# Adaptive-norm layer with RG-LRU, retention mixer and top-two grouped mixture of experts

A Trainium2 kernel in raw Bass, and a series of changes to it. Each change is traced through the code, then its result is given.

The kernel runs one layer over 512 prompt tokens and 64 sample tokens as five tiles: modulated norms, a convolution with RG-LRU, a four-head retention mixer, an output projection, and a routed mixture of 16 experts. Sync streams weight pieces through the nine slots of `ring`, PE multiplies into eight PSUM banks, ACT and DVE evacuate and transform, and Pool and ACT issue most of the other transfers. `arena` is one SBUF block whose regions are reused from phase to phase. DVE sets `over` when some expert has more than 128 tokens; then every engine but Pool takes a dense loop over all experts, and otherwise tokens are gathered into slots, processed per expert, stored to `slots_dram` and gathered back. Explicit semaphores, each counted up from zero, order all engines and transfers.

## The inputs

The reference program's inputs, by name, type and shape:

~~~text
x_prompt: float32 [1, 512, 1024]
x_sample: float32 [8, 8, 1024]
state_conv: float32 [1, 8, 3, 512]
state_lru: float32 [1, 8, 512]
state_ret: float32 [1, 8, 4, 128, 128]
c_prompt: float32 [1, 1024]
c_sample: float32 [8, 1024]
w_mod: float32 [1, 1024, 6144]
b_mod: float32 [1, 6144]
norm_pre_mix: float32 [1, 1024]
norm_post_mix: float32 [1, 1024]
norm_pre_ffn: float32 [1, 1024]
norm_post_ffn: float32 [1, 1024]
w_in: float32 [1, 1024, 3072]
conv_w: float32 [1, 4, 512]
conv_b: float32 [1, 512]
w_rgate: float32 [1, 8, 64, 64]
b_rgate: float32 [1, 8, 64]
w_igate: float32 [1, 8, 64, 64]
b_igate: float32 [1, 8, 64]
lru_lambda: float32 [1, 512]
ret_gn_w: float32 [1, 512]
w_out: float32 [1, 1024, 1024]
w_router_group: float32 [1, 1024, 4]
b_router_group: float32 [1, 4]
w_router_expert: float32 [1, 1024, 16]
b_router_expert: float32 [1, 16]
w_exp_gate: float32 [1, 16, 1024, 256]
w_exp_up: float32 [1, 16, 1024, 256]
w_exp_down: float32 [1, 16, 256, 1024]
~~~

## The kernel

This version passes the check below. Parts that the changes do not touch are left out, as marked.

~~~python
import math
from contextlib import ExitStack
import numpy as np
import concourse.bass as bass
from concourse import mybir
ALU = mybir.AluOpType
ACT = mybir.ActivationFunctionType
AX = mybir.AxisListType
F32 = mybir.dt.float32
F16 = mybir.dt.float16
I32 = mybir.dt.int32
U32 = mybir.dt.uint32
P = 128
D = 1024
SEQ = 512
DB, DT = 8, 8
NS = DB * DT
NTOK = SEQ + NS
KT = D // P
DL = 512
MT = DL // P
CONVW = 4
NH = 4
DK = 128
PAST = 4096
NE = 16
NG = 4
EPG = 4
FE = 256
FT = FE // P
NORM_EPS = 1e-6
GN_EPS = 1e-5
TILES = SEQ // P + 1
SROWS = NS
XRW = 3 + SEQ + DB * (3 + DT)
NMOD = 3
SLOTS = 9
CAPACITY = P
AHEAD = 3
SLOT = 2048
LOG_G = [math.log1p(-(2.0 ** (-5.0 - h))) for h in range(NH)]
GAMMA_CHUNK = [math.exp(P * g) for g in LOG_G]
GAMMA_STEP = [math.exp(DT * g) for g in LOG_G]
C_ID = 0
C_MP = C_ID + P
C_MS = C_MP + P
C_COS = C_MS + NS
C_SIN = C_COS + TILES * 64
C_DQ = C_SIN + TILES * 64
C_DK = C_DQ + 2 * NH
C_BM = C_DK + 2 * NH
C_REV = C_BM + DB
C_TRI = C_REV + NG
C_IOTA = C_TRI + P
C_TOK = C_IOTA + P
C_VALID = C_TOK + TILES
C_BASE = C_VALID + TILES
NCONST = C_BASE + NE
def rows(t):
    return P if t < TILES - 1 else SROWS
# ... lines 61 to 90 left out
def weight_pieces():
    out = [("mod", 0, k) for k in range(KT)]
    out += [("in", 0, 0), ("in", 0, 1)] + [("mod", 1, k) for k in range(KT)]
    out += [("in", 1, 0), ("in", 1, 1)] + [("mod", 2, k) for k in range(KT)]
    out += [("in", c, h) for c in range(2, 6) for h in range(2)]
    out += [("out", n, h) for n in range(2) for h in range(2)]
    for e in range(NE):
        out += [("wg", e, 0), ("wu", e, 0), ("wd", e, 0)]
    return out
def used_up(piece):
    kind, a, b = piece
    if kind == "mod":
        return {0: 0, 1: 10, 2: 30}[a] + b
    if kind == "in":
        return {0: 15.5, 1: 35.5}.get(a, 50 + a)
    if kind == "out":
        return 60
    return 70 + a + (1.5 if kind == "wd" else 0)
# ... lines 109 to 119 left out
def build(nc, x_prompt, x_sample, state_conv, state_lru, state_ret, c_prompt, c_sample, w_mod, b_mod,
# ... lines 121 to 126 left out
    with ExitStack() as ctx:
        def sb(name, shape, dt=F32):
            return ctx.enter_context(nc.sbuf_tensor(name, shape, dt))
        def sem(name):
            return ctx.enter_context(nc.semaphore(name))
        mod_rows_dram = nc.dram_tensor("mod_rows_dram", (1 + DB, 6 * D), F32, kind="Internal").ap()
        u2_dram = nc.dram_tensor("u2_dram", (NTOK, D), F32, kind="Internal").ap()
        slots_dram = nc.dram_tensor("slots_dram", (NE * P, D), F32, kind="Internal").ap()
        bank = [ctx.enter_context(nc.psum_tensor(f"bank{i}", [P, 512], F32)) for i in range(8)]
# ... lines 136 to 165 left out
        arena = sb("arena", [P, 14336])
        def region(at, *dims):
            v = arena[:, at:at + int(np.prod(dims))]
            if len(dims) == 2:
                v = v.rearrange("p (a b) -> p a b", b=dims[1])
            return v
        xn = region(0, TILES, D)
        bm = region(5120, NMOD, 512)
        nm = region(6656, NMOD, 512)
        crow = hy[0:32, 0:2, :].rearrange("p a b -> p (a b)")[:, 0:D]
        par = hy[0:8, 2, 0:DL]
        srow = hy[0:32, 3, 0:DL]
        xr = [region(8192 + i * XRW, XRW) for i in range(2)]
        xc = [region(9408 + i * NTOK, NTOK) for i in range(2)]
        ge = [region(10560 + i * NTOK, NTOK) for i in range(2)]
        R, I, Q = (region(11712 + i * NTOK, NTOK) for i in range(3))
        A = region(13440, NTOK)
        Z = ge[1]
        qs, ks, tB, tS, kr1, vv1, gg1, kr0, vv0, gg0, qr, S, qT, kT, sm, ob = (
            region(i * 512, 512) for i in range(16))
        kr, vv, gg = [kr0, kr1], [vv0, vv1], [gg0, gg1]
        s0 = [region(0, DB, DK), region(1024, DB, DK)]
        vblk = region(2048, DB, DK)
        tab = {n: region(8192 + i * D, D)
               for i, n in enumerate(("g1p", "g1s", "a2p", "a2s", "s2p", "s2s"))}
        tab["g2p"], tab["g2s"] = tab["a2p"], tab["a2s"]
        t1 = region(3072, D)
        u2 = [region(4096, D), region(5120, D)]
        junk = region(6144, D)
        Y = region(0, TILES, D)
        hb = [region(5120 + i * FE, FE) for i in range(2)]
        hg = [region(5632 + i * FE, FE) for i in range(2)]
        hT = [region(6144 + i * FE, FE) for i in range(2)]
        xg = [region(i * D, D) for i in range(2)]
        xgT = [region(2048 + i * D, KT, P) for i in range(2)]
        eo = [region(6656 + i * D, D) for i in range(2)]
        hit = [arena[:, 8704 + i * 320:8704 + (i + 1) * 320].bitcast(F16)
               .rearrange("p (t s) -> p t s", s=P) for i in range(2)]
        og = [[region(5120 + (2 * i + k) * D, D) for k in range(2)] for i in range(2)]
        yj = region(9216, D)
        gx = rtb[:, 0:25].rearrange("p (t g) -> p t g", g=5)
        rtop, rtmp, rm1, rm2 = (rtb[:, 25 + 5 * i:30 + 5 * i] for i in range(4))
        rgrp, rsel, rin, rin2, roh1, roh2 = (
            rtb[:, 48 + 20 * i:68 + 20 * i].rearrange("p (t g) -> p t g", g=NG) for i in range(6))
        oh = [region(13200 + i * TILES * NE, TILES, NE) for i in range(2)]
        rank, rank1, place = (region(13200 + i * TILES * NE, TILES, NE) for i in range(2, 5))
        count1 = region(13600, 1)
        gcol = region(13640, TILES, 1)
        slotf = region(13616, TILES)
        ident = con[:, C_ID:C_ID + P]
        cosv = con[:, C_COS:C_COS + TILES * 64].rearrange("p (t d) -> p t d", d=64)
# ... lines 217 to 219 left out
        stT = rowsT[:, 288:416].rearrange("p (m r) -> p m r", r=32)
        s_c = sem("s_c")
        s_zero = sem("s_zero")
        s_x = sem("s_x")
        s_con = sem("s_con")
        s_par = sem("s_par")
        s_bm = sem("s_bm")
        s_wg = sem("s_wg")
# ... lines 228 to 288 left out
        s_u2Te = sem("s_u2Te")
        s_rtr = sem("s_rtr")
        s_lg = sem("s_lg")
        s_gexp = sem("s_gexp")
        s_gin = sem("s_gin")
        s_gates = sem("s_gates")
        s_u2st = [sem("s_u2st0"), sem("s_u2st1")]
        s_half = sem("s_half")
        s_rsel = sem("s_rsel")
        s_rank = sem("s_rank")
        s_over = sem("s_over")
        s_hit = sem("s_hit")
        s_tokn = sem("s_tokn")
# ... lines 302 to 310 left out
        s_hte = sem("s_hte")
        s_down = sem("s_down")
        s_eoa = sem("s_eoa")
        s_eod = sem("s_eod")
        s_ost = [sem("s_ost0"), sem("s_ost1")]
        s_place = sem("s_place")
        s_og = [sem("s_og0"), sem("s_og1")]
        s_f = sem("s_f")
        s_fw = sem("s_fw")
        s_h1 = sem("s_h1")
        s_h1e = sem("s_h1e")
        s_h2 = sem("s_h2")
        s_hTp = sem("s_hTp")
        s_hTe = sem("s_hTe")
        s_dn = sem("s_dn")
        s_y = sem("s_y")
        s_fsq = sem("s_fsq")
        s_g2 = sem("s_g2")
# ... lines 329 to 365 left out
        def weights(eng, piece):
            eng.wait_ge(landed[slot[piece]], 16 * nth[piece])
            return ring[:, slot[piece], :]
        def spread(eng, parts, done):
            for name, k in parts:
                eng.dma_start(tab[name + "p"], mod_rows_dram[0:1, k * D:(k + 1) * D]
                              .to_broadcast([P, D])).then_inc(done, 16)
                for b in range(DB):
                    eng.dma_start(tab[name + "s"][b * DT:(b + 1) * DT, :],
                                  mod_rows_dram[1 + b:2 + b, k * D:(k + 1) * D]
                                  .to_broadcast([DT, D])).then_inc(done, 16)
        block = ctx.enter_context(nc.Block())
        def overflow(eng):
            eng.wait_ge(s_over, 1)
            return eng.value_load(over[0:1, 0:1], min_val=0, max_val=1) > 0
        @block.sync
        def _(sp):
            def load(p):
                kind, a, b = p
                if before[p] is not None:
                    sp.wait_ge(*used[before[p]])
                dst = ring[:, slot[p], :]
                if kind == "mod":
                    src = w_mod[0, b * P:(b + 1) * P, a * 2048:(a + 1) * 2048]
                elif kind in ("in", "out"):
                    w = w_in if kind == "in" else w_out
                    src = w[0, b * 4 * P:(b + 1) * 4 * P, a * 512:(a + 1) * 512].rearrange(
                        "(k p) n -> p k n", p=P)
                    dst = dst.rearrange("p (k n) -> p k n", n=512)
                elif kind == "wd":
                    src = w_exp_down[0, a].rearrange("(k p) n -> p k n", p=P)
                    dst = dst.rearrange("p (k n) -> p k n", n=D)
                else:
                    w = w_exp_gate if kind == "wg" else w_exp_up
                    src = w[0, a].rearrange("(k p) n -> p k n", p=P)
                    dst = dst.rearrange("p (k n) -> p k n", n=FE)
                sp.dma_start(dst, src).then_inc(landed[slot[p]], 16)
            for p in weight_pieces():
                if p not in late:
                    load(p)
            with sp.If(overflow(sp)):
                for p in early:
                    sp.wait_ge(landed[slot[p]], 16 * nth[p])
                with sp.Fori(0, NE) as e:
                    sp.wait_ge(s_y, e * TILES + 1)
                    for j, (w, n) in enumerate(((w_exp_gate, FE), (w_exp_up, FE), (w_exp_down, D))):
                        sp.dma_start(ring[:, j, :].rearrange("p (k n) -> p k n", n=n),
                                     w[0, bass.ds(e, 1)].rearrange("a (k p) n -> p (a k) n", p=P))\
                            .then_inc(s_fw, 16)
            with sp.Else():
                for p in late:
                    load(p)
        @block.gpsimd
        def _(pool):
            pool.memset(hy[0:32, 0:2, :], 0.0).then_inc(s_zero, 1)
            pool.memset(ss[:], 1.0).then_inc(s_zero, 1)
            pool.memset(eps[:, 0:1], NORM_EPS).then_inc(s_zero, 1)
            pool.memset(eps[:, 1:2], GN_EPS).then_inc(s_zero, 1)
            for i in range(2):
                pool.memset(xr[i][:, 0:3], 0.0).then_inc(s_zero, 1)
            pool.wait_ge(s_zero, 6)
            pool.memset(nm[0:64, 0, :], 1.0).then_inc(s_zero, 1)
            pool.wait_ge(s_zero, 7)
            pool.memset(nm[64:128, 1, :], 1.0).then_inc(s_zero, 1)
            pool.wait_ge(s_zero, 1)
            pool.dma_start(crow[0:1, :], c_prompt).then_inc(s_c, 16)
            pool.dma_start(crow[1:1 + DB, :], c_sample).then_inc(s_c, 16)
            for r in range(CONVW):
                pool.dma_start(par[r:r + 1, :], conv_w[0, r:r + 1, :]).then_inc(s_par, 16)
            pool.dma_start(par[4:5, :], conv_b).then_inc(s_par, 16)
            pool.dma_start(par[5:6, :], b_rgate.rearrange("a n k -> a (n k)")).then_inc(s_par, 16)
            pool.dma_start(par[6:7, :], b_igate.rearrange("a n k -> a (n k)")).then_inc(s_par, 16)
            pool.dma_start(par[7:8, :], lru_lambda).then_inc(s_par, 16)
            pool.dma_start(srow[0:24, :], state_conv.rearrange("a b w c -> (a b w) c"))\
                .then_inc(s_par, 16)
            pool.dma_start(srow[24:32, :], state_lru[0]).then_inc(s_par, 16)
            for j in range(4):
                pool.dma_start(bm[32 * j:32 * j + 32, :, :],
                               b_mod.rearrange("a (g j n) -> a g j n", g=NMOD, j=4)[:, :, j, :]
                               .to_broadcast([32, NMOD, 512])).then_inc(s_bm, 16)
            for gq, j0, w in ((0, 2, norm_pre_mix), (1, 0, norm_post_mix), (2, 0, norm_pre_ffn),
                              (2, 2, norm_post_ffn)):
# ... lines 448 to 462 left out
            for gq in (1, 2):
                pool.wait_ge(s_modrow, gq + 1)
                for j in range(4):
                    c0 = gq * 2048 + j * 512
                    pool.dma_start(mod_rows_dram[:, c0:c0 + 512], bm[32 * j:32 * j + 1 + DB, gq, :])\
                        .then_inc(s_modst, 16)
            pool.wait_ge(s_modst, 16 * 8)
# ... lines 470 to 482 left out
            for h in range(NH):
# ... lines 484 to 495 left out
                pool.tensor_tensor(
                    out=vblk[0:NS], in0=vv[0][0:NS, None, h * DK:(h + 1) * DK].to_broadcast([NS, DB, DK]),
                    in1=con[0:NS, C_BM:C_BM + DB].unsqueeze(2).to_broadcast([NS, DB, DK]),
                    op=ALU.mult).then_inc(s_vblk, 1)
                if h >= 1:
                    pool.wait_ge(s_snew, 2 * h)
                    pool.dma_start(ret_sample[0, :, h - 1].rearrange("b k e -> k b e"),
                                   s0[(h - 1) % 2]).then_inc(s_ssto, 16)
            pool.wait_ge(s_snew, 2 * NH)
            pool.dma_start(ret_sample[0, :, NH - 1].rearrange("b k e -> k b e"),
                           s0[(NH - 1) % 2]).then_inc(s_ssto, 16)
            pool.wait_ge(s_u2, TILES)
            spread(pool, (("g2", 5),), s_g2)
            for k in range(2):
                pool.wait_ge(s_u2st[k], 16 * ((TILES + 1 - k) // 2))
            with pool.If(overflow(pool)):
                pool.nop()
            with pool.Else():
                for e in range(NE):
                    pool.wait_ge(s_idx, e + 1)
                    if e >= 2:
                        pool.wait_ge(s_xgT, e - 1)
                    pool.indirect_dma_start(
                        out=xg[e % 2], out_offset=None, in_=u2_dram,
                        in_offset=bass.IndirectOffsetOnAxis(ap=slot_tok[:, e:e + 1], axis=0))\
                        .then_inc(s_xg[e % 2], 16)
                pool.wait_ge(s_place, 1)
                for k in range(2):
                    pool.wait_ge(s_ost[k], 16 * NE // 2)
                for t in range(TILES):
                    n = rows(t)
                    if t >= 2:
                        pool.wait_ge(s_f, t - 1)
                    for k in range(2):
                        pool.indirect_dma_start(
                            out=og[t % 2][k][0:n], out_offset=None, in_=slots_dram,
                            in_offset=bass.IndirectOffsetOnAxis(ap=tok_slot[0:n, k, t:t + 1],
                                                                axis=0))\
                            .then_inc(s_og[t % 2], 16)
            pool.wait_ge(s_store, 16 * 5)
            pool.wait_ge(s_ssto, 16 * NH)
        @block.tensor
        def _(pe):
            def mm(out, lhsT, rhs, first, last):
                return nc.tensor.matmul(out, lhsT, rhs, start=first, stop=last)
            def turn(out, src):
                return nc.tensor.transpose(out, src, ident[0:src.shape[0], 0:src.shape[0]])
            pe.wait_ge(s_con, 16)
            pe.wait_ge(s_silu, 1)
            pe.wait_ge(s_par, 16 * 10)
            for k in range(KT):
                turn(bank[0][:, 32 * k:32 * k + 32], crow[:, k * P:(k + 1) * P])
            for m in range(MT):
                turn(bank[0][:, 256 + 8 * m:264 + 8 * m], par[:, m * P:(m + 1) * P])
            for m in range(MT):
                last = turn(bank[0][:, 288 + 32 * m:320 + 32 * m], srow[:, m * P:(m + 1) * P])
            last.then_inc(s_setupT, 1)
            def turn_x(k, b):
                for t in range(TILES - 1):
                    last = turn(bank[b][:, t * P:(t + 1) * P], xn[:, t, k * P:(k + 1) * P])
                last.then_inc(s_uTp, 1)
            pe.wait_ge(s_xn, TILES)
            for k in range(7):
                turn_x(k, k + 1)
            def mod_step(gq, k, b):
                w = weights(pe, ("mod", gq, k))
                for j in range(4):
                    last = mm(bank[b][32 * j:32 * j + 32, :], cT[:, k, :],
                              w[:, j * 512:(j + 1) * 512], k == 0, k == KT - 1)
                last.then_inc(s_mod, 1)
# ... lines 566 to 569 left out
            for q in range(4):
                last = turn(bank[0][:, q * P:(q + 1) * P], bm[:, 0, q * P:(q + 1) * P])
            last.then_inc(s_modTp, 1)
            pe.wait_ge(s_uTa, 1)
# ... lines 574 to 665 left out
            def scores(t):
                n = rows(t)
                pe.wait_ge(s_qkTe, t + 1)
                if t >= 1:
                    pe.wait_ge(s_sm, t)
                for h in range(NH):
                    last = mm(bank[6][0:n, h * n:(h + 1) * n], kT[:, h * P:h * P + n],
                              qT[:, h * P:h * P + n], True, True)
                last.then_inc(s_sc, 1)
# ... lines 675 to 692 left out
            def turn_out(t):
                n = rows(t)
                pe.wait_ge(s_ob, t + 1)
                for h in range(NH):
                    last = turn(bank[4][:, h * P:h * P + n], ob[0:n, h * P:(h + 1) * P])
                last.then_inc(s_obT, 1)
# ... lines 699 to 753 left out
            def turn_u2(t):
# ... lines 755 to 760 left out
                for hf in range(2):
                    for k in range(4):
                        last = turn(bank[4 + hf][:, k * P:k * P + n],
                                    u2[t % 2][0:n, (4 * hf + k) * P:(4 * hf + k + 1) * P])
                    last.then_inc(s_u2T, 1)
# ... lines 766 to 793 left out
            with pe.If(overflow(pe)):
                wg = ring[:, 0, :].rearrange("p (k n) -> p k n", n=FE)
                wu = ring[:, 1, :].rearrange("p (k n) -> p k n", n=FE)
                wd = ring[:, 2, :].rearrange("p (k n) -> p k n", n=D)
                with pe.Fori(0, NE) as e:
                    pe.wait_ge(s_fw, (e + 1) * 48)
                    for t in range(TILES):
                        n = rows(t)
                        pe.wait_ge(s_h2, e * TILES + t + 1)
                        for j, w in enumerate((wg, wu)):
                            for k in range(KT):
                                last = mm(bank[0][0:n, j * FE:(j + 1) * FE],
                                          uT[:, k, t * P:t * P + n], w[:, k, :], k == 0,
                                          k == KT - 1)
                        last.then_inc(s_h1, 1)
                        pe.wait_ge(s_h2, e * TILES + t + 2)
                        for k in range(FT):
                            last = turn(bank[2][:, k * P:(k + 1) * P],
                                        hg[0][:, k * P:(k + 1) * P])
                        last.then_inc(s_hTp, 1)
                        pe.wait_ge(s_hTe, e * TILES + t + 1)
                        pe.wait_ge(s_y, e * TILES + t + 1)
                        for c in range(2):
                            for k in range(FT):
                                last = mm(bank[4 + c][0:n, :], hT[0][:, k * P:k * P + n],
                                          wd[:, k, c * 512:(c + 1) * 512], k == 0, k == FT - 1)
                        last.then_inc(s_dn, 1)
            with pe.Else():
                def slot_tokens(e):
                    pe.wait_ge(s_hit, e + 1)
                    if e >= 1:
                        pe.wait_ge(s_idx, e)
                    for t in range(TILES):
                        last = mm(bank[7][:, 128:129], hit[e % 2][:, t, :], tok[:, t:t + 1],
                                  t == 0, t == TILES - 1)
                    last.then_inc(s_tokn, 1)
                def turn_input(e):
                    pe.wait_ge(s_xg[e % 2], 16 * (e // 2 + 1))
                    if e >= 1:
                        pe.wait_ge(s_xgTa, e)
                        pe.wait_ge(s_xgTd, e)
                    for k in range(KT):
                        last = turn(bank[2 + k // 4][:, (k % 4) * P:(k % 4 + 1) * P],
                                    xg[e % 2][:, k * P:(k + 1) * P])
                    last.then_inc(s_xgT, 1)
# ... lines 839 to 850 left out
                def turn_hidden(e):
                    pe.wait_ge(s_hm, e + 1)
                    if e >= 1:
                        pe.wait_ge(s_hte, e)
                    for k in range(FT):
                        last = turn(bank[6][:, k * P:(k + 1) * P], hg[e % 2][:, k * P:(k + 1) * P])
                    last.then_inc(s_ht, 1)
                def expert_out(e):
# ... lines 859 to 882 left out
        def _(act):
            def f(out, src, func, done, **kw):
                return nc.scalar.activation(out, src, func, **kw).then_inc(done, 1)
# ... lines 886 to 889 left out
            act.dma_start(con[:], consts).then_inc(s_con, 16)
            act.wait_ge(s_c, 32)
            f(crow, crow, ACT.Silu, s_silu)
            act.wait_ge(s_zero, 4)
            act.wait_ge(s_x, 32)
            for t in range(TILES):
# ... lines 896 to 979 left out
            def take_qkT(t):
                n = rows(t)
                act.wait_ge(s_qkT, t + 1)
                if t:
                    act.wait_ge(s_o, t)
                for dst, b in ((qT, 4), (kT, 5)):
                    f(dst.rearrange("p (h i) -> p h i", i=P)[:, :, 0:n],
                      bank[b][:].rearrange("p (h i) -> p h i", i=P)[:, :, 0:n], ACT.Copy,
                      s_act if b == 4 else s_qkTe)
            def take_obT(t):
                n = rows(t)
                act.wait_ge(s_obT, t + 1)
                f(outbT[:, :, t * P:t * P + n],
                  bank[4][:].rearrange("p (h i) -> p h i", i=P)[:, :, 0:n], ACT.Copy, s_obTe)
            def deviation(t):
                n = rows(t)
                act.wait_ge(s_var, t + 1)
                f(grs[0:n], gmv[0:n, :, 1], ACT.Sqrt, s_dev, bias=eps[0:n, 1:2])
            act.wait_ge(s_modst, 16 * 8)
            for t in range(TILES + 1):
                for c in range(4):
                    if t < TILES:
                        take(t, c)
                    if t and c == 0:
                        take_qkT(t - 1)
                    if t == TILES and c == 2:
                        act.wait_ge(s_cross, NH)
                        f(sm[:, 0:NH * NS], bank[7][:, 0:NH * NS], ACT.Copy, s_oTe)
                    if t and c == 3:
                        deviation(t - 1)
                        take_obT(t - 1)
            def square_m(t):
                n = rows(t)
                act.wait_ge(s_out, t + 1)
                for c in range(2):
                    f(junk[0:n, c * 512:(c + 1) * 512], bank[2 * (t % 2) + c][0:n], ACT.Square,
                      s_msq, accum_out=ss[0:n, 1, t, c:c + 1])
                act.wait_ge(s_msq, 2 * t + 2)
                f(ss[0:n, 1, t, 1:2], ss[0:n, 1, t, 1:2], ACT.Identity, s_msum, scale=1.0 / D,
                  bias=eps[0:n, 0:1])
                act.wait_ge(s_msum, t + 1)
                f(ss[0:n, 1, t, 0:1], ss[0:n, 1, t, 0:1], ACT.Sqrt, s_mrms, scale=1.0 / D,
                  bias=ss[0:n, 1, t, 1:2])
            def square_x(t):
                n = rows(t)
                act.wait_ge(s_x1, t + 1)
                f(junk[0:n], x[0:n, t], ACT.Square, s_xsq, accum_out=ss[0:n, 2, t, 0:1])
                act.wait_ge(s_xsq, t + 1)
                f(ss[0:n, 2, t, 0:1], ss[0:n, 2, t, 0:1], ACT.Sqrt, s_x1rms, scale=1.0 / D,
                  bias=eps[0:n, 0:1])
            def take_u2T(t):
                n = rows(t)
                for hf in range(2):
                    act.wait_ge(s_u2T, 2 * t + hf + 1)
                    f(uT[:, 4 * hf:4 * hf + 4, t * P:t * P + n],
                      bank[4 + hf][:].rearrange("p (k i) -> p k i", i=P)[:, :, 0:n], ACT.Copy,
                      s_u2Te)
            for t in range(TILES + 1):
                if t < TILES:
                    square_m(t)
                    square_x(t)
                    act.wait_ge(s_u2, t + 1)
                    act.dma_start(u2_dram[t * P:t * P + rows(t), :], u2[t % 2][0:rows(t)])\
                        .then_inc(s_u2st[t % 2], 16)
                if t:
                    take_u2T(t - 1)
            act.wait_ge(s_gin, 1)
            f(gx[:, :, 0:NG], gx[:, :, 0:NG], ACT.Exp, s_gexp)
            act.wait_ge(s_gin, 2)
            f(gx[:, :, 4:5], gx[:, :, 4:5], ACT.Exp, s_gexp)
            for k in range(2):
                act.wait_ge(s_u2st[k], 16 * ((TILES + 1 - k) // 2))
            with act.If(overflow(act)):
                with act.Fori(0, NE) as e:
                    for t in range(TILES):
                        n = rows(t)
                        act.wait_ge(s_h1, e * TILES + t + 1)
                        f(hb[0][0:n], bank[0][0:n, 0:FE], ACT.Silu, s_h1e)
                        act.wait_ge(s_hTp, e * TILES + t + 2)
                        act.wait_ge(s_dn, e * TILES + t + 1)
                        f(hT[0].rearrange("p (k i) -> p k i", i=P)[:, :, 0:n],
                          bank[2][:, 0:FE].rearrange("p (k i) -> p k i", i=P)[:, :, 0:n],
                          ACT.Copy, s_hTe)
            with act.Else():
                def take_input(e):
                    act.wait_ge(s_xgT, e + 1)
                    if e >= 2:
                        act.wait_ge(s_in, e - 1)
                    f(xgT[e % 2][:, 0:4, :].rearrange("p k i -> p (k i)"), bank[2][:], ACT.Copy,
                      s_xgTa)
                def take_out(e):
                    act.wait_ge(s_down, e + 1)
                    if e >= 2:
                        act.wait_ge(s_ost[e % 2], 16 * (e // 2))
                    f(eo[e % 2][:, 0:512], bank[4][:], ACT.Copy, s_eoa)
                def store_out(e):
                    act.wait_ge(s_eoa, e + 1)
                    act.wait_ge(s_eod, e + 1)
                    act.dma_start(slots_dram[e * P:(e + 1) * P, :], eo[e % 2])\
                        .then_inc(s_ost[e % 2], 16)
                take_input(0)
# ... lines 1081 to 1097 left out
            def store_y(t):
                act.wait_ge(s_fin, t + 1)
                dst = (y_prompt[0, t * P:(t + 1) * P, :] if t < TILES - 1
                       else y_sample.rearrange("b t d -> (b t) d"))
                act.dma_start(dst, x[0:rows(t), t, :]).then_inc(s_yout, 16)
            for t in range(TILES):
                n = rows(t)
                act.wait_ge(s_f, t + 1)
                if t:
                    act.wait_ge(s_fsq, t)
# ... lines 1108 to 1116 left out
        def _(dve):
            v = nc.vector
            count = [0]
            def link(ins):
                count[0] += 1
                ins.then_inc(s_vec, 1)
                dve.wait_ge(s_vec, count[0])
# ... lines 1124 to 1149 left out
            def mod_rows(gq, b):
                if gq == 0:
                    dve.wait_ge(s_bm, 16 * 12)
                    dve.wait_ge(s_zero, 8)
                    link(v.tensor_scalar(bm[64:128, 0, :], bm[64:128, 0, :], 1.0, None, ALU.add))
                    link(v.tensor_scalar(bm[0:64, 2, :], bm[0:64, 2, :], 1.0, None, ALU.add))
                dve.wait_ge(s_mod, KT * (gq + 1))
                link(v.tensor_tensor(out=bm[:, gq], in0=bank[b][:], in1=bm[:, gq], op=ALU.add))
                v.tensor_tensor(out=bm[:, gq], in0=bm[:, gq], in1=nm[:, gq], op=ALU.mult)\
                    .then_inc(s_modrow, 1)
# ... lines 1160 to 1180 left out
            def conv(m):
# ... lines 1182 to 1194 left out
                for j in range(1, CONVW):
# ... lines 1196 to 1198 left out
                    last = v.scalar_tensor_tensor(out=osm, in0=smp[:, :, j:j + DT],
                                                  scalar=parT[:, m, j:j + 1], in1=osm,
                                                  op0=ALU.mult, op1=ALU.add)
                    link(last) if j < CONVW - 1 else last.then_inc(s_conv, 1)
            def rg_lru(m):
                dve.wait_ge(s_sig, 2 * m + 2)
# ... lines 1205 to 1226 left out
            def gated(m):
                dve.wait_ge(s_yge, m + 1)
                dve.wait_ge(s_h, m + 1)
                v.tensor_tensor(out=hy[:, m], in0=hy[:, m], in1=ge[m % 2], op=ALU.mult)\
                    .then_inc(s_hy, 1)
# ... lines 1232 to 1312 left out
            def gate_weight(t):
                n = rows(t)
                dve.wait_ge(s_pe, 4 * t + 4)
                dve.wait_ge(s_misc, 16 * 5)
                v.tensor_tensor(out=gg[t % 2][0:n], in0=gg[t % 2][0:n], in1=gnw[0:n], op=ALU.mult)\
                    .then_inc(s_gg, 1)
            def sample_states():
                for h in range(NH):
                    dve.wait_ge(s_cross, h + 1)
                    for n in range(2):
                        part = s0[h % 2][:, 4 * n:4 * n + 4, :].rearrange("p b e -> p (b e)")
                        dve.wait_ge(s_skv, 2 * h + n + 1)
                        link(v.tensor_tensor(out=part, in0=part, in1=bank[4 + n][:], op=ALU.add))
                        v.tensor_scalar(part, part, GAMMA_STEP[h], None, ALU.mult)\
                            .then_inc(s_snew, 1)
# ... lines 1328 to 1343 left out
            def after_mixer(t):
# ... lines 1345 to 1357 left out
                v.tensor_tensor(out=x[0:n, t], in0=x[0:n, t], in1=t1[0:n], op=ALU.add)\
                    .then_inc(s_x1, 1)
                dve.wait_ge(s_x1rms, t + 1)
                link(v.reciprocal(ss[0:n, 2, t, 0:1], ss[0:n, 2, t, 0:1]))
                if t >= 2:
                    dve.wait_ge(s_u2T, 2 * (t - 1))
                    dve.wait_ge(s_u2st[t % 2], 16 * (t // 2))
                link(v.scalar_tensor_tensor(
                    out=u2[t % 2][0:n], in0=x[0:n, t], scalar=ss[0:n, 2, t, 0:1],
                    in1=tab["a2" + tag(t)][0:n], op0=ALU.mult, op1=ALU.mult))
                v.tensor_tensor(out=u2[t % 2][0:n], in0=u2[t % 2][0:n],
                                in1=tab["s2" + tag(t)][0:n], op=ALU.add).then_inc(s_u2, 1)
            def take_logits(t):
                n = rows(t)
                dve.wait_ge(s_rtr, t + 1)
                v.tensor_tensor(out=logit[0:n, t], in0=bank[6][0:n, 0:NG + NE], in1=brt[0:n],
                                op=ALU.add).then_inc(s_lg, 1)
# ... lines 1375 to 1388 left out
            def tt(out, a, b, op):
                link(v.tensor_tensor(out=out, in0=a, in1=b, op=op))
            def first_max(src, top, onehot):
                link(v.tensor_reduce(out=top, in_=src, axis=AX.X, op=ALU.max))
                tt(onehot, src, top.unsqueeze(2).to_broadcast(T5), ALU.is_equal)
                tt(onehot, onehot, rev, ALU.mult)
                link(v.tensor_reduce(out=rtmp, in_=onehot, axis=AX.X, op=ALU.max))
                tt(onehot, onehot, rtmp.unsqueeze(2).to_broadcast(T5), ALU.is_equal)
# ... lines 1397 to 1400 left out
            for e in range(EPG):
                tt(rsel, le.rearrange("p t (g e) -> p t g e", e=EPG)[:, :, :, e], rgrp, ALU.mult)
                link(v.tensor_reduce(out=rin[:, :, e], in_=rsel, axis=AX.X, op=ALU.add))
            first_max(rin, rm1, roh1)
            link(v.tensor_scalar(rsel, roh1, -3.0e38, None, ALU.mult))
            link(v.tensor_scalar(rin2, roh1, -1.0, 1.0, ALU.mult, ALU.add))
            tt(rin2, rin2, rin, ALU.mult)
            tt(rin2, rin2, rsel, ALU.add)
            first_max(rin2, rm2, roh2)
            v.tensor_tensor(out=gx[:, :, 4], in0=rm2, in1=rm1, op=ALU.subtract).then_inc(s_gin, 1)
            for k, r in enumerate((roh1, roh2)):
                link(v.tensor_tensor(
# ... lines 1413 to 1419 left out
            tt(rtmp, rtmp, rtop, ALU.mult)
            link(v.reciprocal(rm1, rtmp))
            tt(rm2, gx[:, :, 4], rm1, ALU.mult)
            dve.wait_ge(s_rank, 1)
            link(v.tensor_reduce(out=count1, in_=bank[7][:, TILES * NE:(TILES + 1) * NE], axis=AX.X,
                                 op=ALU.max))
            v.tensor_scalar(over[:], count1, float(CAPACITY), None, ALU.is_gt).then_inc(s_over, 1)
            for k in range(2):
                dve.wait_ge(s_u2st[k], 16 * ((TILES + 1 - k) // 2))
            with dve.If(overflow(dve)):
                gv = lambda r: r.rearrange("p t (g e) -> p (t g) e", e=EPG)
                w16 = lambda w: w.unsqueeze(2).to_broadcast([P, TILES, NE])
                v.tensor_tensor(out=oh[0], in0=oh[0], in1=w16(rm1), op=ALU.mult).then_inc(s_fb, 1)
                v.tensor_tensor(out=oh[1], in0=oh[1], in1=w16(rm2), op=ALU.mult).then_inc(s_fb, 1)
                dve.wait_ge(s_fb, 2)
                v.tensor_tensor(out=gates[:], in0=oh[0], in1=oh[1], op=ALU.add).then_inc(s_fb, 1)
                v.memset(Y.rearrange("p t d -> p (t d)"), 0.0).then_inc(s_fb, 1)
                dve.wait_ge(s_fb, 4)
                for s in (s_h2, s_hTp, s_dn, s_y):
                    dve.engine_nop().then_inc(s, 1)
                with dve.Fori(0, NE) as e:
                    dve.wait_ge(s_h2, e * TILES + 1)
                    v.tensor_copy(gcol, gates[:, :, bass.ds(e, 1)]).then_inc(s_gcol, 1)
                    dve.wait_ge(s_gcol, e + 1)
                    for t in range(TILES):
                        n = rows(t)
                        dve.wait_ge(s_h1e, e * TILES + t + 1)
                        dve.wait_ge(s_hTp, e * TILES + t + 1)
                        v.scalar_tensor_tensor(out=hg[0][0:n], in0=hb[0][0:n],
                                               scalar=gcol[0:n, t, 0:1],
                                               in1=bank[0][0:n, FE:2 * FE], op0=ALU.mult,
                                               op1=ALU.mult).then_inc(s_h2, 1)
                        dve.wait_ge(s_dn, e * TILES + t + 2)
                        dve.wait_ge(s_y, e * TILES + 1)
                        for c in range(2):
                            o = Y[0:n, t, c * 512:(c + 1) * 512]
                            last = v.tensor_tensor(out=o, in0=o, in1=bank[4 + c][0:n], op=ALU.add)
                        last.then_inc(s_y, 1)
                dve.wait_ge(s_y, NE * TILES + 1)
                dve.engine_nop().then_inc(s_f, TILES)
            with dve.Else():
                steps = [0]
                def then(ins):
                    steps[0] += 1
                    ins.then_inc(s_sp, 1)
                    dve.wait_ge(s_sp, steps[0])
                ranks = bank[7][:, 0:TILES * NE].rearrange("p (t e) -> p t e", e=NE)
                then(v.scalar_tensor_tensor(out=rank1.rearrange("p t e -> p (t e)"),
                                            in0=bank[7][:, 0:TILES * NE], scalar=1.0,
                                            in1=sel[:].rearrange("p t e -> p (t e)"), op0=ALU.add,
# ... lines 1470 to 1473 left out
                def hits(e):
                    if e >= 2:
                        dve.wait_ge(s_tokn, e - 1)
                    shape = [P, TILES, P]
                    v.tensor_tensor(out=hit[e % 2],
                                    in0=con[:, None, C_IOTA:C_IOTA + P].to_broadcast(shape),
                                    in1=rank1[:, :, e:e + 1].to_broadcast(shape),
                                    op=ALU.is_equal).then_inc(s_hit, 1)
                def numbers(e):
                    dve.wait_ge(s_tokn, e + 1)
                    v.tensor_copy(slot_tok[:, e:e + 1], bank[7][:, 128:129]).then_inc(s_idx, 1)
                def take_input(e):
                    dve.wait_ge(s_xgT, e + 1)
                    if e >= 2:
                        dve.wait_ge(s_in, e - 1)
                    v.tensor_copy(xgT[e % 2][:, 4:8, :].rearrange("p k i -> p (k i)"), bank[3][:])\
                        .then_inc(s_xgTd, 1)
                def take_out(e):
                    dve.wait_ge(s_down, e + 1)
                    if e >= 2:
                        dve.wait_ge(s_ost[e % 2], 16 * (e // 2))
                    v.tensor_copy(eo[e % 2][:, 512:1024], bank[5][:]).then_inc(s_eod, 1)
# ... lines 1496 to 1498 left out
                for k in range(2):
                    then(v.tensor_tensor(out=oh[k], in0=oh[k], in1=place, op=ALU.mult))
                    then(v.tensor_reduce(out=slotf, in_=oh[k], axis=AX.X, op=ALU.add))
                    last = v.tensor_copy(tok_slot[:, k], slotf)
                    then(last) if k == 0 else last.then_inc(s_place, 1)
                take_input(0)
                for e in range(NE):
# ... lines 1506 to 1508 left out
                    if e >= 2:
                        dve.wait_ge(s_ht, e - 1)
                    v.tensor_tensor(out=hg[e % 2], in0=hb[e % 2], in1=bank[e % 2][:, FE:2 * FE],
                                    op=ALU.mult).then_inc(s_hm, 1)
                    if e + AHEAD < NE:
                        numbers(e + AHEAD)
                    if e:
                        take_out(e - 1)
                    if e + 1 < NE:
                        take_input(e + 1)
                take_out(NE - 1)
                for t in range(TILES):
                    n = rows(t)
                    dve.wait_ge(s_og[t % 2], 32 * (t // 2 + 1))
                    then(v.tensor_scalar(Y[0:n, t], og[t % 2][0][0:n], rm1[0:n, t:t + 1], None,
                                         ALU.mult))
                    v.scalar_tensor_tensor(out=Y[0:n, t], in0=og[t % 2][1][0:n],
                                           scalar=rm2[0:n, t:t + 1], in1=Y[0:n, t], op0=ALU.mult,
                                           op1=ALU.add).then_inc(s_f, 1)
            for t in range(TILES):
                n = rows(t)
                dve.wait_ge(s_frms, t + 1)
                link(v.reciprocal(ss[0:n, 3, t, 0:1], ss[0:n, 3, t, 0:1]))
# ... lines 1532 to 1538 left out
_INS = ['x_prompt', 'x_sample', 'state_conv', 'state_lru', 'state_ret', 'c_prompt', 'c_sample',
        'w_mod', 'b_mod', 'norm_pre_mix', 'norm_post_mix', 'norm_pre_ffn', 'norm_post_ffn', 'w_in',
        'conv_w', 'conv_b', 'w_rgate', 'b_rgate', 'w_igate', 'b_igate', 'lru_lambda', 'ret_gn_w',
        'w_out', 'w_router_group', 'b_router_group', 'w_router_expert', 'b_router_expert',
        'w_exp_gate', 'w_exp_up', 'w_exp_down']
_OUTS = [(1, SEQ, D), (DB, DT, D), (1, 1, CONVW - 1, DL), (1, 1, DL), (1, 1, NH, DK, DK),
         (1, DB, CONVW - 1, DL), (1, DB, DL), (1, DB, NH, DK, DK)]
def kernel(**inputs):
    import concourse.bacc as _bacc
# ... lines 1548 to 1550 left out
    for name in _INS:
        a = np.ascontiguousarray(inputs[name])
        arrays[f"in_{name}_dram"] = a
        args.append(nc.dram_tensor(f"in_{name}_dram", a.shape, F32, kind="ExternalInput").ap())
    arrays["in_consts_dram"] = shape_constants()
    args.append(nc.dram_tensor("in_consts_dram", (P, NCONST), F32, kind="ExternalInput").ap())
    for i, shape in enumerate(_OUTS):
        args.append(nc.dram_tensor(f"out_{i}_dram", shape, F32, kind="ExternalOutput").ap())
# ... lines 1559 to 1562 left out
~~~

## The check

Each version is built for the chip and then run in the instruction-level simulator with its race detector on. The run must end, and the outputs must be finite and agree with the reference within bounds. A version can fail by a data race (a PSUM bank conflict among them), a semaphore race, a deadlock, NaN or inf, wrong values, a read of memory that it has not written, or a refusal by the build. The simulator fills memory that was never written with NaN and refuses most reads of bytes that still belong to an earlier tile.

## Change 1, to the kernel above

~~~diff
--- before.py
+++ after.py
@@ -407,7 +407,7 @@
                 for p in early:
                     sp.wait_ge(landed[slot[p]], 16 * nth[p])
                 with sp.Fori(0, NE) as e:
-                    sp.wait_ge(s_y, e * TILES + 1)
+                    sp.wait_ge(s_y, e * TILES)
                     for j, (w, n) in enumerate(((w_exp_gate, FE), (w_exp_up, FE), (w_exp_down, D))):
                         sp.dma_start(ring[:, j, :].rearrange("p (k n) -> p k n", n=n),
                                      w[0, bass.ds(e, 1)].rearrange("a (k p) n -> p (a k) n", p=P))\
@@ -799,20 +799,20 @@
                     pe.wait_ge(s_fw, (e + 1) * 48)
                     for t in range(TILES):
                         n = rows(t)
-                        pe.wait_ge(s_h2, e * TILES + t + 1)
+                        pe.wait_ge(s_h2, e * TILES + t)
                         for j, w in enumerate((wg, wu)):
                             for k in range(KT):
                                 last = mm(bank[0][0:n, j * FE:(j + 1) * FE],
                                           uT[:, k, t * P:t * P + n], w[:, k, :], k == 0,
                                           k == KT - 1)
                         last.then_inc(s_h1, 1)
-                        pe.wait_ge(s_h2, e * TILES + t + 2)
+                        pe.wait_ge(s_h2, e * TILES + t + 1)
                         for k in range(FT):
                             last = turn(bank[2][:, k * P:(k + 1) * P],
                                         hg[0][:, k * P:(k + 1) * P])
                         last.then_inc(s_hTp, 1)
                         pe.wait_ge(s_hTe, e * TILES + t + 1)
-                        pe.wait_ge(s_y, e * TILES + t + 1)
+                        pe.wait_ge(s_y, e * TILES + t)
                         for c in range(2):
                             for k in range(FT):
                                 last = mm(bank[4 + c][0:n, :], hT[0][:, k * P:k * P + n],
@@ -1055,8 +1055,8 @@
                         n = rows(t)
                         act.wait_ge(s_h1, e * TILES + t + 1)
                         f(hb[0][0:n], bank[0][0:n, 0:FE], ACT.Silu, s_h1e)
-                        act.wait_ge(s_hTp, e * TILES + t + 2)
-                        act.wait_ge(s_dn, e * TILES + t + 1)
+                        act.wait_ge(s_hTp, e * TILES + t + 1)
+                        act.wait_ge(s_dn, e * TILES + t)
                         f(hT[0].rearrange("p (k i) -> p k i", i=P)[:, :, 0:n],
                           bank[2][:, 0:FE].rearrange("p (k i) -> p k i", i=P)[:, :, 0:n],
                           ACT.Copy, s_hTe)
@@ -1435,27 +1435,25 @@
                 v.tensor_tensor(out=gates[:], in0=oh[0], in1=oh[1], op=ALU.add).then_inc(s_fb, 1)
                 v.memset(Y.rearrange("p t d -> p (t d)"), 0.0).then_inc(s_fb, 1)
                 dve.wait_ge(s_fb, 4)
-                for s in (s_h2, s_hTp, s_dn, s_y):
-                    dve.engine_nop().then_inc(s, 1)
                 with dve.Fori(0, NE) as e:
-                    dve.wait_ge(s_h2, e * TILES + 1)
+                    dve.wait_ge(s_h2, e * TILES)
                     v.tensor_copy(gcol, gates[:, :, bass.ds(e, 1)]).then_inc(s_gcol, 1)
                     dve.wait_ge(s_gcol, e + 1)
                     for t in range(TILES):
                         n = rows(t)
                         dve.wait_ge(s_h1e, e * TILES + t + 1)
-                        dve.wait_ge(s_hTp, e * TILES + t + 1)
+                        dve.wait_ge(s_hTp, e * TILES + t)
                         v.scalar_tensor_tensor(out=hg[0][0:n], in0=hb[0][0:n],
                                                scalar=gcol[0:n, t, 0:1],
                                                in1=bank[0][0:n, FE:2 * FE], op0=ALU.mult,
                                                op1=ALU.mult).then_inc(s_h2, 1)
-                        dve.wait_ge(s_dn, e * TILES + t + 2)
-                        dve.wait_ge(s_y, e * TILES + 1)
+                        dve.wait_ge(s_dn, e * TILES + t + 1)
+                        dve.wait_ge(s_y, e * TILES)
                         for c in range(2):
                             o = Y[0:n, t, c * 512:(c + 1) * 512]
                             last = v.tensor_tensor(out=o, in0=o, in1=bank[4 + c][0:n], op=ALU.add)
                         last.then_inc(s_y, 1)
-                dve.wait_ge(s_y, NE * TILES + 1)
+                dve.wait_ge(s_y, NE * TILES)
                 dve.engine_nop().then_inc(s_f, TILES)
             with dve.Else():
                 steps = [0]
~~~

The change removes the four `engine_nop` increments that DVE made before the overflow loop and lowers the loop's thresholds on `s_h2`, `s_hTp`, `s_dn` and `s_y` by one. Two things are to be checked: whether every wait on these four semaphores still names the same completed instruction, and whether the first pass, whose lowered waits ask for zero, finds `ring`, `bank[0]` and `bank[4 + c]` free.

Each pass of the expert loop adds five to `s_h2`, `s_hTp`, `s_dn` and `s_y`, one per tile. Without the nops the counts start at 0 instead of 1, and the eleven waits on them in sync, PE, ACT and DVE each fall by one. PE's `pe.wait_ge(s_h2, e * TILES + t + 1)` is met by DVE's product for tile t, DVE's `s_dn` wait at `e * TILES + t + 1` by that tile's down matmuls, and `NE * TILES`, 80, by the last addition into `Y`. Every wait above zero names the instruction it named with the offset.

In the first pass sync and PE still enter through `overflow`, which waits for `s_over`. Between that increment and the removed nops DVE only awaited its own steps and the `u2` stores behind `s_u2st`, read `over`, scaled `oh`, summed `gates` and cleared `Y`; none of these touches `ring` or a bank. Sync still awaits every piece in `early` before it writes `ring[:, j, :]`, and PE still awaits `s_fw` at 48 before `bank[0]` and `s_hTe` at 1 before `bank[4 + c]`. Everything else that used those places earlier stays ordered by `s_over`.

Verdict: it passes the check.

Result: the version passed the check.

## Change 2, to the kernel above

This one passes the check and is taken as given; a later change starts from it.

~~~diff
--- before.py
+++ after.py
@@ -400,6 +400,18 @@
                     src = w[0, a].rearrange("(k p) n -> p k n", p=P)
                     dst = dst.rearrange("p (k n) -> p k n", n=FE)
                 sp.dma_start(dst, src).then_inc(landed[slot[p]], 16)
+            sp.wait_ge(s_zero, 1)
+            sp.dma_start(crow[0:1, :], c_prompt).then_inc(s_c, 16)
+            sp.dma_start(crow[1:1 + DB, :], c_sample).then_inc(s_c, 16)
+            for r in range(CONVW):
+                sp.dma_start(par[r:r + 1, :], conv_w[0, r:r + 1, :]).then_inc(s_par, 16)
+            sp.dma_start(par[4:5, :], conv_b).then_inc(s_par, 16)
+            sp.dma_start(par[5:6, :], b_rgate.rearrange("a n k -> a (n k)")).then_inc(s_par, 16)
+            sp.dma_start(par[6:7, :], b_igate.rearrange("a n k -> a (n k)")).then_inc(s_par, 16)
+            sp.dma_start(par[7:8, :], lru_lambda).then_inc(s_par, 16)
+            sp.dma_start(srow[0:24, :], state_conv.rearrange("a b w c -> (a b w) c"))\
+                .then_inc(s_par, 16)
+            sp.dma_start(srow[24:32, :], state_lru[0]).then_inc(s_par, 16)
             for p in weight_pieces():
                 if p not in late:
                     load(p)
@@ -427,18 +439,6 @@
             pool.memset(nm[0:64, 0, :], 1.0).then_inc(s_zero, 1)
             pool.wait_ge(s_zero, 7)
             pool.memset(nm[64:128, 1, :], 1.0).then_inc(s_zero, 1)
-            pool.wait_ge(s_zero, 1)
-            pool.dma_start(crow[0:1, :], c_prompt).then_inc(s_c, 16)
-            pool.dma_start(crow[1:1 + DB, :], c_sample).then_inc(s_c, 16)
-            for r in range(CONVW):
-                pool.dma_start(par[r:r + 1, :], conv_w[0, r:r + 1, :]).then_inc(s_par, 16)
-            pool.dma_start(par[4:5, :], conv_b).then_inc(s_par, 16)
-            pool.dma_start(par[5:6, :], b_rgate.rearrange("a n k -> a (n k)")).then_inc(s_par, 16)
-            pool.dma_start(par[6:7, :], b_igate.rearrange("a n k -> a (n k)")).then_inc(s_par, 16)
-            pool.dma_start(par[7:8, :], lru_lambda).then_inc(s_par, 16)
-            pool.dma_start(srow[0:24, :], state_conv.rearrange("a b w c -> (a b w) c"))\
-                .then_inc(s_par, 16)
-            pool.dma_start(srow[24:32, :], state_lru[0]).then_inc(s_par, 16)
             for j in range(4):
                 pool.dma_start(bm[32 * j:32 * j + 32, :, :],
                                b_mod.rearrange("a (g j n) -> a g j n", g=NMOD, j=4)[:, :, j, :]
@@ -1005,8 +1005,9 @@
                     if t == TILES and c == 2:
                         act.wait_ge(s_cross, NH)
                         f(sm[:, 0:NH * NS], bank[7][:, 0:NH * NS], ACT.Copy, s_oTe)
+                    if t and c == 2:
+                        deviation(t - 1)
                     if t and c == 3:
-                        deviation(t - 1)
                         take_obT(t - 1)
             def square_m(t):
                 n = rows(t)
@@ -1037,12 +1038,13 @@
             for t in range(TILES + 1):
                 if t < TILES:
                     square_m(t)
+                if t:
+                    take_u2T(t - 1)
+                if t < TILES:
                     square_x(t)
                     act.wait_ge(s_u2, t + 1)
                     act.dma_start(u2_dram[t * P:t * P + rows(t), :], u2[t % 2][0:rows(t)])\
                         .then_inc(s_u2st[t % 2], 16)
-                if t:
-                    take_u2T(t - 1)
             act.wait_ge(s_gin, 1)
             f(gx[:, :, 0:NG], gx[:, :, 0:NG], ACT.Exp, s_gexp)
             act.wait_ge(s_gin, 2)
~~~

## Change 3, on top of change 2

~~~diff
--- before.py
+++ after.py
@@ -201,7 +201,7 @@
         eo = [region(6656 + i * D, D) for i in range(2)]
         hit = [arena[:, 8704 + i * 320:8704 + (i + 1) * 320].bitcast(F16)
                .rearrange("p (t s) -> p t s", s=P) for i in range(2)]
-        og = [[region(5120 + (2 * i + k) * D, D) for k in range(2)] for i in range(2)]
+        og = [[ring[:, t, k * D:(k + 1) * D] for k in range(2)] for t in range(TILES)]
         yj = region(9216, D)
         gx = rtb[:, 0:25].rearrange("p (t g) -> p t g", g=5)
         rtop, rtmp, rm1, rm2 = (rtb[:, 25 + 5 * i:30 + 5 * i] for i in range(4))
@@ -314,7 +314,7 @@
         s_eod = sem("s_eod")
         s_ost = [sem("s_ost0"), sem("s_ost1")]
         s_place = sem("s_place")
-        s_og = [sem("s_og0"), sem("s_og1")]
+        s_og = [sem(f"s_og{t}") for t in range(TILES)]
         s_f = sem("s_f")
         s_fw = sem("s_fw")
         s_h1 = sem("s_h1")
@@ -524,14 +524,12 @@
                     pool.wait_ge(s_ost[k], 16 * NE // 2)
                 for t in range(TILES):
                     n = rows(t)
-                    if t >= 2:
-                        pool.wait_ge(s_f, t - 1)
                     for k in range(2):
                         pool.indirect_dma_start(
-                            out=og[t % 2][k][0:n], out_offset=None, in_=slots_dram,
+                            out=og[t][k][0:n], out_offset=None, in_=slots_dram,
                             in_offset=bass.IndirectOffsetOnAxis(ap=tok_slot[0:n, k, t:t + 1],
                                                                 axis=0))\
-                            .then_inc(s_og[t % 2], 16)
+                            .then_inc(s_og[t], 16)
             pool.wait_ge(s_store, 16 * 5)
             pool.wait_ge(s_ssto, 16 * NH)
         @block.tensor
@@ -1521,10 +1519,10 @@
                 take_out(NE - 1)
                 for t in range(TILES):
                     n = rows(t)
-                    dve.wait_ge(s_og[t % 2], 32 * (t // 2 + 1))
-                    then(v.tensor_scalar(Y[0:n, t], og[t % 2][0][0:n], rm1[0:n, t:t + 1], None,
+                    dve.wait_ge(s_og[t], 32)
+                    then(v.tensor_scalar(Y[0:n, t], og[t][0][0:n], rm1[0:n, t:t + 1], None,
                                          ALU.mult))
-                    v.scalar_tensor_tensor(out=Y[0:n, t], in0=og[t % 2][1][0:n],
+                    v.scalar_tensor_tensor(out=Y[0:n, t], in0=og[t][1][0:n],
                                            scalar=rm2[0:n, t:t + 1], in1=Y[0:n, t], op0=ALU.mult,
                                            op1=ALU.add).then_inc(s_f, 1)
             for t in range(TILES):
~~~

The change moves the gather buffers `og` into `ring`, gives each tile its own pair and `s_og` semaphore, and drops the gathers' wait on `s_f`. Two things are to be checked: whether all weight reads from `ring` slots 0 to 4 are finished when the gathers write there, and whether each `s_og[t]` wait for 32 covers exactly the two gathers that DVE then reads.

`ring[:, t, k * D:(k + 1) * D]` places tile t's pair in slot t, and two rows of 1024 fill the 2048 of a slot. Before any of these gathers Pool awaits `s_ost[0]` and `s_ost[1]` at 128 each, which is all eight stores per buffer. `store_out` waits for `s_eoa` and `s_eod`, whose copies wait for `s_down` at `e + 1`. The sixteenth store therefore follows the down matmuls of expert 15, whose weights end `weight_pieces()`. The TensorE page of the Trainium skill states that matmuls complete in program order, so all weight reads are finished. PE awaited `landed` for each piece before reading it, so the loads into slots 0 to 4 are finished as well.

Each `s_og[t]` is raised by two gathers of 16, so 32 is its full total and no other tile adds to it. DVE then reads `og[t][0][0:n]` and `og[t][1][0:n]`, the rows those two gathers fill. Each half of a slot is written once in this loop, so no gather overwrites a buffer that DVE still reads, and the `s_f` wait had nothing left to protect.

Verdict: it passes the check.

Result: the version passed the check.

## Change 4, on top of change 1

~~~diff
--- before.py
+++ after.py
@@ -292,7 +292,7 @@
         s_gexp = sem("s_gexp")
         s_gin = sem("s_gin")
         s_gates = sem("s_gates")
-        s_u2st = [sem("s_u2st0"), sem("s_u2st1")]
+        s_u2st = sem("s_u2st")
         s_half = sem("s_half")
         s_rsel = sem("s_rsel")
         s_rank = sem("s_rank")
@@ -506,8 +506,7 @@
                            s0[(NH - 1) % 2]).then_inc(s_ssto, 16)
             pool.wait_ge(s_u2, TILES)
             spread(pool, (("g2", 5),), s_g2)
-            for k in range(2):
-                pool.wait_ge(s_u2st[k], 16 * ((TILES + 1 - k) // 2))
+            pool.wait_ge(s_u2st, 16 * TILES)
             with pool.If(overflow(pool)):
                 pool.nop()
             with pool.Else():
@@ -808,8 +807,8 @@
                         last.then_inc(s_h1, 1)
                         pe.wait_ge(s_h2, e * TILES + t + 1)
                         for k in range(FT):
-                            last = turn(bank[2][:, k * P:(k + 1) * P],
-                                        hg[0][:, k * P:(k + 1) * P])
+                            last = turn(bank[2][:, k * P:k * P + n],
+                                        hg[0][0:n, k * P:(k + 1) * P])
                         last.then_inc(s_hTp, 1)
                         pe.wait_ge(s_hTe, e * TILES + t + 1)
                         pe.wait_ge(s_y, e * TILES + t)
@@ -1040,15 +1039,13 @@
                     square_x(t)
                     act.wait_ge(s_u2, t + 1)
                     act.dma_start(u2_dram[t * P:t * P + rows(t), :], u2[t % 2][0:rows(t)])\
-                        .then_inc(s_u2st[t % 2], 16)
+                        .then_inc(s_u2st, 16)
                 if t:
                     take_u2T(t - 1)
             act.wait_ge(s_gin, 1)
             f(gx[:, :, 0:NG], gx[:, :, 0:NG], ACT.Exp, s_gexp)
             act.wait_ge(s_gin, 2)
             f(gx[:, :, 4:5], gx[:, :, 4:5], ACT.Exp, s_gexp)
-            for k in range(2):
-                act.wait_ge(s_u2st[k], 16 * ((TILES + 1 - k) // 2))
             with act.If(overflow(act)):
                 with act.Fori(0, NE) as e:
                     for t in range(TILES):
@@ -1361,7 +1358,7 @@
                 link(v.reciprocal(ss[0:n, 2, t, 0:1], ss[0:n, 2, t, 0:1]))
                 if t >= 2:
                     dve.wait_ge(s_u2T, 2 * (t - 1))
-                    dve.wait_ge(s_u2st[t % 2], 16 * (t // 2))
+                    dve.wait_ge(s_u2st, 16 * (t - 1))
                 link(v.scalar_tensor_tensor(
                     out=u2[t % 2][0:n], in0=x[0:n, t], scalar=ss[0:n, 2, t, 0:1],
                     in1=tab["a2" + tag(t)][0:n], op0=ALU.mult, op1=ALU.mult))
@@ -1424,8 +1421,6 @@
             link(v.tensor_reduce(out=count1, in_=bank[7][:, TILES * NE:(TILES + 1) * NE], axis=AX.X,
                                  op=ALU.max))
             v.tensor_scalar(over[:], count1, float(CAPACITY), None, ALU.is_gt).then_inc(s_over, 1)
-            for k in range(2):
-                dve.wait_ge(s_u2st[k], 16 * ((TILES + 1 - k) // 2))
             with dve.If(overflow(dve)):
                 gv = lambda r: r.rearrange("p t (g e) -> p (t g) e", e=EPG)
                 w16 = lambda w: w.unsqueeze(2).to_broadcast([P, TILES, NE])
~~~

The change merges the two `s_u2st` semaphores into one, removes the ACT and DVE waits on it before the overflow branch, and transposes only `n` rows of `hg[0]`. Two things are to be checked: whether `s_u2st` at `16 * (t - 1)` proves that the store from `u2[t % 2]` is complete, and whether all `u2` stores are complete before `Y` or `hb` overwrites those bytes.

ACT stores tile 0 from `u2[0]` and tile 1 from `u2[1]`, and both now add 16 to the one `s_u2st`. At t = 2 DVE first awaits `s_x1rms` at 3. ACT raises that in `square_x(2)`, which stands after the issue of both stores, and ACT awaits neither. Both can be in flight when DVE reaches `dve.wait_ge(s_u2st, 16 * (t - 1))`, which asks for 16.

The DMA page of the Trainium skill states that transfers spread over up to 16 engines need not complete in issue order, and that two in flight on one semaphore can fill each other's count. A mixture of both can supply the 16 while tile 0's still reads `u2[0]`. DVE then overwrites `u2[0]` with tile 2. The count does not name the store it must cover.

The removed waits leave a second fault: in the overflow branch DVE's memset of `Y` covers `u2[0]` at 4096 and ACT's `hb[0]` overlaps `u2[1]` at 5120, while only Pool awaits `16 * TILES`. That lies after the tile loop, so the ambiguous wait is met first.

Verdict: it fails with a semaphore race.

Result: the version failed with a semaphore race.

~~~text
SemaphoreRace: DVE (I-3898) waits for semaphore $183 s_u2st >= 16, which can be met by Activation (I-2885) (incremented it to 16) and also by Activation (I-2898) (incremented it to 32): on hardware the wait may pass after either.
~~~
